# A change to a kernel

A Trainium2 kernel in raw Bass. Each change is traced through the code before it is run; then its result is given, and at the end why.

## The inputs

From the reference program:

~~~python
D_MODEL = 1024
BATCH = 1
SEQ = 512
DEPTH = 2
N_MIXERS = 2
N_META = 16
N_S5_LAYERS = (DEPTH + N_MIXERS - 1) // N_MIXERS
N_ATTN_LAYERS = DEPTH // N_MIXERS
S5_GROUP = 16
S5_GROUPS = D_MODEL // S5_GROUP
S5_STATE = 64
DT_MIN = 1e-3
DT_MAX = 1e-1
DA_HEADS = 8
DA_HEAD_DIM = D_MODEL // DA_HEADS // 2
DA_V_DIM = 2 * DA_HEAD_DIM
ROPE_THETA = 10000.0
Q_BLOCK = 128
D_FF = 256 * ((int(8 * D_MODEL / 3) + 255) // 256)
CONV_WIDTH = 3
EPS = 1e-6
kernel_name = "hybrid_s5_diffattn_convffn"
~~~

The reference program's inputs, by name, type and shape:

~~~text
x: float32 [1, 512, 1024]
meta_tokens: float32 [16, 1024]
norm_mix_gain: float32 [2, 1024]
norm_ffn_gain: float32 [2, 1024]
s5_a_re: float32 [1, 64, 64]
s5_a_im: float32 [1, 64, 64]
s5_log_dt: float32 [1, 64]
s5_b_re: float32 [1, 64, 64, 16]
s5_b_im: float32 [1, 64, 64, 16]
s5_c_re: float32 [1, 64, 16, 64]
s5_c_im: float32 [1, 64, 16, 64]
s5_d: float32 [1, 1024]
s5_w_glu: float32 [1, 1024, 2048]
s5_b_glu: float32 [1, 2048]
attn_w_qkv: float32 [1, 1024, 3072]
attn_lambda: float32 [1, 4, 64]
attn_subln_gain: float32 [1, 128]
attn_w_o: float32 [1, 1024, 1024]
ffn_w_up: float32 [2, 1024, 5632]
ffn_conv_w: float32 [2, 3, 5632]
ffn_conv_b: float32 [2, 5632]
ffn_w_down: float32 [2, 2816, 1024]
final_norm_gain: float32 [1024]
~~~

## The kernel

This version passes the check below. Parts that the changes do not touch are left out, as marked.

~~~python
import math
from contextlib import ExitStack
import numpy as np
import concourse.bass as bass
from concourse import mybir
F32 = mybir.dt.float32
F32R = mybir.dt.float32r
ACT = mybir.ActivationFunctionType
ALU = mybir.AluOpType
AX = mybir.AxisListType
P = 128
D = 1024
CT = D // P
META = 16
SEQ = 512
L = META + SEQ
# ... lines 17 to 21 left out
NK = L // T
BG = P // GC
NP, BQ = G // 2, BG // 2
HEADS, HD = 8, 64
LAMBDA_INIT = 0.8 - 0.6 * math.exp(-0.3 * 1)
CONV_W, CONV_B, GAIN_MIX, GAIN_FFN, B_GLU, SUBLN = 0, 264, 352, 368, 384, 400
PV_COLS = 401
U_GLU, U_UP0, U_DN0, U_QKV, U_WO, U_UP1, U_DN1, U_END = 0, 16, 60, 84, 108, 116, 160, 182
ALL = ((0, 264), (264, 264))
FROM12 = ((12, 258), (270, 258))
FROM16 = ((16, 256), (272, 256))
TILES = ((0, META),) + tuple((META + P * i, P) for i in range(SEQ // P))
NT = len(TILES)
NQ = NT - 1
NS = HEADS * NQ + 1
FIRST_STEP = (HEADS - 1) * NQ
def step_of(h, i):
    return h * NQ + i + (h == HEADS - 1)
def place_of(s):
    if s == FIRST_STEP:
        return HEADS - 1, NQ
    return (s // NQ, s % NQ) if s < FIRST_STEP else (HEADS - 1, s - 1 - FIRST_STEP)
# ... lines 44 to 55 left out
FREE = 1
MID = NK // 2
def shape_constants():
# ... lines 59 to 65 left out
    first_mask = np.where((k <= q) & (k // META == q // META), 0.0, 2.0 ** 100).astype(np.float32)
# ... lines 67 to 86 left out
def build(nc, inp, out):
    ds = bass.ds
    consts = nc.inline_tensor(shape_constants(), name="shape_constants").ap()
    ctx = ExitStack()
    with ctx:
# ... lines 92 to 100 left out
        hT = at("hT", [P, CT, L], F32)
# ... lines 102 to 129 left out
        qk0 = at("qk0", [P, 2 * HEADS, META], F32, offset=O_ACTH + 4 * L)
        O_VTOK = O_ACTH + 4 * L + 2 * HEADS * META
        vtok = at("vtok", [P, NT, D], F32, offset=O_VTOK)
        O_OT = O_VTOK + NT * D
        oH = at("oH", [P, CT, L], F32R, offset=O_OT)
        oL = at("oL", [P, CT, L], F32R, offset=O_OT + CT * L)
# ... lines 136 to 147 left out
        v0T = att("v0T", [P, HEADS, META])
        V0 = att("V0", [P, P])
        mask0 = att("mask0", [P, P])
        mask0B = att("mask0B", [P, P], mybir.dt.bfloat16)
        identB = att("identB", [P, P], mybir.dt.bfloat16)
        maskB = att("maskB", [P, P], mybir.dt.bfloat16)
        osq = att("osq", [P, P])
        ytok = at("ytok", [P, SEQ // P, D], F32, offset=O_HG)
        ysq = at("ysq", [P, 2, D // 2], F32, offset=O_HG + 4 * D)
        END = (229344 - WORDS0) // 4
        assert top[0] <= END, (top[0], END)
        ident, swap64, swap32, mask = (cst[:, i * P:(i + 1) * P] for i in range(4))
        sgn, nsgn = cst[:, 512:513], cst[:, 513:514]
        ps = ctx.enter_context(nc.psum_tensor("ps", [P, 8, 512], F32))
        def pspan(slot, spans):
            return ps[:, 2 * slot:2 * slot + 2, 0:spans[0][1]]
        def span(ap, spans):
            t0, w = spans[0]
            return ap[:, t0:t0 + 2 * w].rearrange("p (a b) -> p a b", a=2)
        ps_row = ps[:, :, :].rearrange("p b t -> p (b t)")
        def score_base(i):
            return (112, 640) if i == NQ - 1 else (0, 512)
        def score_row(i, c):
            b = score_base(i)[c]
            return ps_row[:, b:b + n_keys(i)]
        def score_rows(i):
            b0, b1 = score_base(i)
            return ps_row[:, b0:2 * b1 - b0].rearrange("p (c k) -> p c k", c=2)[:, :, 0:n_keys(i)]
        def probs_at(i):
            b = 2 * 512 + 384 if i == NQ - 1 else 3 * 512
            return ps_row[:, b:b + n_tiles(i) * P]
        def out_at(i):
            return ps[:, 3, 384:512] if i < 2 or i == NQ else ps[:, 2, 0:P]
        def turned(h):
            return ps[:, 2 if h < HEADS - 2 else (0, 3)[h - (HEADS - 2)]]
        vt = u[:, 0, 2:2 + L]
        def unit_bank(n):
# ... lines 185 to 192 stand in the diff
        w_used = sem("w_used")
        glu_w = inp["s5_w_glu"]
        qkv_w, wo_w = inp["attn_w_qkv"], inp["attn_w_o"]
        up_w, down_w = inp["ffn_w_up"], inp["ffn_w_down"]
        def cols(mat, c0, r0=0, nk=8):
            return mat[r0:r0 + nk * P, ds(c0, P)].rearrange("(k p) c -> p k c", p=P)
        def load_unit(sp, n, src, slot, nk=8):
            if not isinstance(n, int) or n >= 2:
                sp.wait_ge(w_lo, n - 1)
            sp.dma_start(raw[:, slot % 2, 0:nk, :], src).then_inc(raw_in[slot % 2], 16)
        def split_hi(act, n, slot, half, nk=8):
            act.wait_ge(raw_in[slot % 2], half * 16 + 16)
            if not isinstance(n, int) or n >= 4:
                act.wait_ge(w_used, n - 3)
            nc.scalar.activation(wH[:, slot, 0:nk], raw[:, slot % 2, 0:nk], ACT.Copy).then_inc(w_hi, 1)
        def split_lo(pool, n, slot, nk=8):
            pool.wait_ge(w_hi, n + 1)
            nc.gpsimd.tensor_tensor(wL[:, slot, 0:nk], raw[:, slot % 2, 0:nk], wH[:, slot, 0:nk].bitcast(F32),
                                    ALU.subtract).then_inc(w_lo, 1)
        def unit_products(pe, n, slot, bank, xH, xL, spans, kt0, nk, first, last, ready=None, done=True, k0=0):
            pe.wait_ge(w_hi, n + 1)
            pe.wait_ge(w_lo, n + 1)
            for k in range(nk):
                kt = kt0 + k
                if ready is not None:
                    ready(kt)
                for w, x, s0, s1 in ((wH, xH, True, False), (wH, xL, False, False), (wL, xH, False, True)):
                    for b, (t0, tw) in enumerate(spans):
                        mm = nc.tensor.matmul(ps[:, bank + b, 0:tw], w[:, slot, k0 + k, :], x[:, kt, t0:t0 + tw],
                                              start=first and k == 0 and s0,
                                              stop=last and k == nk - 1 and s1)
            if done:
                mm.then_inc(w_used, 1)
        O = [O_HG]
        def s5(name, shape, region, dt=F32):
# ... lines 228 to 355 left out
        h_new = [sem(f"h_new{i}") for i in range(4)]
# ... lines 357 to 383 left out
        rope_ps = sem("rope_ps")
# ... lines 385 to 387 left out
        v_set = sem("v_set")
# ... lines 389 to 400 left out
        o_set = sem("o_set")
# ... lines 402 to 434 left out
        def ffn_loads(sp, l):
            nu, nd = (U_UP0, U_DN0) if l == 0 else (U_UP1, U_DN1)
            with sp.Fori(0, FT // 2) as i:
                for c in range(4):
                    load_unit(sp, i * 4 + (nu + c), cols(up_w[l], i * (2 * P) + ((c % 2) * FF + (c // 2) * P)), c)
            if l == 1:
                rows = lambda kt: down_w[1][ds(kt * P, P), :].rearrange("p (k c) -> p k c", c=P)
                with sp.Fori(0, FT // 4) as i:
                    for c in range(4):
                        load_unit(sp, i * 4 + (nd + c), rows(i * 4 + c), c)
                for kt in range(FT - FT % 4, FT):
                    load_unit(sp, nd + kt, rows(kt), kt % 4)
                return
            with sp.Fori(0, 2) as i:
# ... lines 449 to 453 left out
        def _(sp):
# ... lines 455 to 480 left out
            for c, name in enumerate(("s5_c_re", "s5_c_im")):
# ... lines 482 to 506 left out
            for n in range(3 * HEADS):
                load_unit(sp, U_QKV + n, cols(qkv_w[0], (n % 3) * D + (n // 3) * P), n % 4)
                if n == 4:
                    sp.wait_ge(w_used, U_QKV)
                    sp.dma_start(mask0[:, :], consts[:, 514 + 2 * L:514 + 2 * L + P]).then_inc(mask0_in, 16)
            with sp.Fori(0, 2) as i:
                for c in range(4):
                    load_unit(sp, i * 4 + (U_WO + c), cols(wo_w[0], i * (4 * P) + c * P), c)
# ... lines 515 to 522 left out
        def _(pe):
            for s in (v_turned, ot_ps):
                pe.sem_inc(s, FREE)
# ... lines 526 to 652 left out
            def glu_part(n, k0, k1):
                bank = (4, 2, 0, 6)[n % 4]
                if k0 == 0:
                    pe.wait_ge(w_hi, n + 1)
                    pe.wait_ge(w_lo, n + 1)
# ... lines 658 to 663 left out
                    else:
                        pe.wait_ge(glu_free, n // 2 + FREE)
                for k in range(k0, k1):
                    if n == 0:
                        pe.wait_ge(z_lo, k + 1)
                    for w, x, s0, s1 in ((wH, actH, True, False), (wH, actL, False, False), (wL, actH, False, True)):
                        for b, (t0, tw) in enumerate(ALL):
                            mm = nc.tensor.matmul(ps[:, bank + b, 0:tw], w[:, n % 4, k, :], x[:, k, t0:t0 + tw],
                                                  start=k == 0 and s0, stop=k == 7 and s1)
                if k1 == 8:
                    mm.then_inc(w_used, 1)
# ... lines 675 to 677 left out
            for t, rows in enumerate((P, P, 96, 49)):
# ... lines 679 to 706 left out
            def hg_ready(i):
                def ready(kt):
                    pe.wait_ge(hg_hi[i], kt + 1)
                    pe.wait_ge(hg_lo[i], kt + 1)
# ... lines 711 to 722 left out
            def ffn(l, spans, spans_down):
                nu, nd = (U_UP0, U_DN0) if l == 0 else (U_UP1, U_DN1)
                def pair(p, q, first=False):
                    if not first:
                        pe.wait_ge(up_free[l], p + FREE)
                    for c in range(2):
                        if first and q and c:
                            pe.wait_ge(stat_sqrt[2 * l], 1)
                        unit_products(pe, p * 2 + (nu + c), 2 * q + c, 4 * (1 - q) + 2 * c, hgH, hgL, spans,
                                      0, 8, True, True)
                def first_pair():
                    for k0, nk in ((0, CT - 1), (CT - 1, 1)):
                        for c in range(2):
                            if l == 0 and c and k0 == 0:
                                pe.wait_ge(glu_sig, CT)
                            last = k0 + nk == CT
                            unit_products(pe, nu + c, c, 4 + 2 * c, hgH, hgL, spans, k0, nk, k0 == 0, last,
                                          hg_ready(2 * l) if c == 0 else None, last, k0)
                if l == 0:
                    pe.wait_ge(glu_free, CT + FREE)
# ... lines 743 to 745 left out
                with pe.Fori(0, FT // 2 - 1) as i:
# ... lines 747 to 751 left out
                pe.wait_ge(up_free[l], FT + FREE)
                with pe.Fori(0, 2) as i:
                    for m in range(4):
                        pe.wait_ge(h_new[1], (i * 4 + (m - 1) if m else i * 3) + FREE)
                        for kc in range(3):
                            def ready(kt):
                                pe.wait_ge(act_hi[l], kt + 1)
                                pe.wait_ge(act_lo[l], kt + 1)
# ... lines 760 to 762 left out
            def down_by_token():
                def residual(t):
                    for ct in range(CT):
                        nc.tensor.matmul(ps[:, 2 * t + ct // 4, (ct % 4) * P:(ct % 4 + 1) * P],
                                         hT[:, ct, META + t * P:META + (t + 1) * P], ident,
                                         is_transpose=True, start=ct % 4 == 0, stop=False)
                def products(kt, t, halves, last=False):
                    n = U_DN1 + kt
                    tok = slice(META + t * P, META + (t + 1) * P)
                    for x, ws in ((actH, (wH, wL)), (actL, (wH,))):
                        for w in ws:
                            for c in halves:
                                mm = nc.tensor.matmul(ps[:, 2 * t + c, :], x[:, kt, tok],
                                                      w[:, n % 4, 4 * c:4 * c + 4], start=False,
                                                      stop=last and w is ws[-1] and x is actL)
                    return mm
                def ready(kt):
                    pe.wait_ge(w_hi, U_DN1 + kt + 1)
                    pe.wait_ge(w_lo, U_DN1 + kt + 1)
                    pe.wait_ge(act_hi[1], kt + 1)
                    pe.wait_ge(act_lo[1], kt + 1)
                pe.wait_ge(up_free[1], FT + FREE)
                residual(2)
                residual(3)
                for kt in range(FT - 4):
                    ready(kt)
                    for t in (2, 3, 0, 1):
                        if kt == 0 and t == 0:
                            pe.wait_ge(up_free[1], FT + 1 + FREE)
                            residual(0)
                            residual(1)
                        mm = products(kt, t, range(2))
                    mm.then_inc(w_used, 1)
                for t in range(SEQ // P):
                    for halves in ((0, 1),) if t < SEQ // P - 1 else ((0,), (1,)):
                        for kt in range(FT - 4, FT):
                            if t == 0:
                                ready(kt)
                            mm = products(kt, t, halves, kt == FT - 1)
                        mm.then_inc(yd_ps, len(halves))
            def unit_part(n, k0, k1):
                if k0 == 0:
                    pe.wait_ge(w_hi, U_QKV + n + 1)
                    pe.wait_ge(w_lo, U_QKV + n + 1)
                    if n < 2:
                        pe.wait_ge(h_new[1], CT - 1 + n + FREE)
                    elif n > 2:
                        old = n - 3 if n < 5 else n - 2
                        if old % 3 < 2:
                            pe.wait_ge(rope_ps, 2 * (old // 3) + old % 3 + 1)
                        else:
                            pe.wait_ge(v_set, old // 3 + 1 + FREE)
                for k in range(k0, k1):
# ... lines 816 to 818 left out
                    for w, x, s0, s1 in ((wH, hgH, True, False), (wH, hgL, False, False), (wL, hgH, False, True)):
                        for b, (t0, tw) in enumerate(ALL):
                            mm = nc.tensor.matmul(ps[:, unit_bank(n) + b, 0:tw], w[:, n % 4, k, :], x[:, k, t0:t0 + tw],
                                                  start=k == 0 and s0, stop=k == 7 and s1)
                if k1 == 8:
                    mm.then_inc(w_used, 1)
            def v_transposes(h):
                pe.wait_ge(v_norm, h + 1 + FREE)
                bank = unit_bank(3 * h + 2)
                for t, (t0, tn) in enumerate(TILES):
                    o = ps[0:tn, bank + 1, 0:P] if t == 0 else ps[:, bank, (t - 1) * P:t * P]
                    mm = nc.tensor.transpose(o, vt[:, t0:t0 + tn], ident)
# ... lines 831 to 833 left out
            def scores(n):
# ... lines 835 to 839 left out
                if i == 0 or i == NQ:
                    pe.wait_ge(qk_set, 2 * h + 3 + FREE)
                if i == NQ - 1 and h >= 2:
                    pe.wait_ge(o_lo, h - 1 + FREE)
# ... lines 844 to 871 left out
            def turn_head(h):
                pe.wait_ge(on_set, h + 1)
                pe.wait_ge(o_lo, h + FREE)
                if h >= HEADS - 2:
                    pe.wait_ge(probs_set, NS)
# ... lines 877 to 881 left out
            def attend(n):
# ... lines 883 to 885 left out
                if n:
                    pe.wait_ge(o_set, n)
                else:
                    pe.wait_ge(v_set, 1 + FREE)
                pe.wait_ge(diff_set, n + 1)
                for t in range(n_tiles(i)):
                    k0 = TILES[t][0]
                    mm = nc.tensor.transpose(probs_at(i)[:, t * P:(t + 1) * P], Ab[:, k0:k0 + P], ident)
                mm.then_inc(pt_ps, 1)
                if n + 2 < NS:
                    scores(n + 2)
                if i == 0 and h >= 2:
                    turn_head(h - 2)
                if n == NS - 1:
                    turn_head(HEADS - 2)
                wo_parts(n, 0)
                if i == 0 and more:
                    unit_part(k_next, 0, 4)
                elif i == 1 and more:
                    unit_part(v_next, 0, 3)
                elif i == 2 and more:
                    unit_part(v_next, 5, 7)
                elif i == 3 and more_q:
                    unit_part(q_next, 1, 5)
                if i == 0 or i == NQ:
                    pe.wait_ge(v_set, h + 1 + FREE)
                if n == NS - 2:
                    pe.wait_ge(probs_set, NS)
                pe.wait_ge(at_set, n + 1)
                for t in range(n_tiles(i)):
                    values = V0[:, :] if i == NQ else vtok[:, t, h * P:(h + 1) * P]
                    mm = nc.tensor.matmul(out_at(i), AT[:, t, :], values, start=t == 0, stop=t == n_tiles(i) - 1)
                mm.then_inc(o_ps, 1)
                if i == 0 and more:
                    unit_part(k_next, 4, 8)
                elif i == 1 and more:
                    unit_part(v_next, 3, 5)
                elif i == 2 and more:
                    unit_part(v_next, 7, 8)
                    if more_q:
                        unit_part(q_next, 0, 1)
                elif i == 3 and more:
                    v_transposes(h + 1)
# ... lines 929 to 961 stand in the diff
                unit_part(1, 0, 1)
                stat_products(1)
                unit_part(1, 1, 8)
                unit_part(2, 0, 8)
                unit_part(3, 0, 3)
                v_transposes(0)
                pe.wait_ge(mask_set, 1)
                scores(0)
                unit_part(3, 3, 5)
                scores(1)
                unit_part(3, 5, 8)
                for n in range(NS):
                    attend(n)
# ... lines 975 to 998 stand in the diff
            qkv_attention()
            out_projection()
            ffn(1, FROM12, FROM16)
        @block.scalar
        def _(act):
            for s in (v_set,):
                act.sem_inc(s, FREE)
            for i, name in enumerate(("s5_a_re", "s5_a_im")):
                act.dma_start(an[:, i], inp[name][0].unsqueeze(1).broadcast_to([G, 2, NST])).then_inc(s_an, 16)
            act.wait_ge(ones_set, 1)
            nc.scalar.activation(lam_e[:, 0:1], eps_col, ACT.Exp)
            act.wait_ge(s_dt, 16)
            for e in range(2):
                ins = nc.scalar.activation(sm[64 * e:64 * e + 64, 1],
                                           dtb[64 * e:64 * e + 64].rearrange("p (q e) -> p q e", e=2)[:, :, e], ACT.Exp)
            ins.then_inc(pro_act_dt, 1)
            act.wait_ge(pro_dve_a, 1)
            nc.scalar.activation(sm[:, 2], sm[:, 9], ACT.Exp)
            nc.scalar.activation(rho[:, :], sm[:, 9], ACT.Exp, scale=8.0)
            act.wait_ge(pro_dve_a, 2)
            nc.scalar.activation(sm[:, 4], sm[:, 10], ACT.Sin)
            nc.scalar.activation(sm[:, 3], sm[:, 6], ACT.Sin).then_inc(pro_act_dt, 1)
            nc.scalar.activation(lam_e[:, 0:1], eps_col, ACT.Sqrt)
            def gather(b):
                act.wait_ge(xb_in[b % 2], (b // 2) * 32 + 32)
                if b:
                    act.wait_ge(u_ps, b)
                else:
                    act.wait_ge(xr_set, 1)
                for j in range(T):
                    ins = nc.scalar.activation(xg[:, :, T - 1 - j], xb[:, b % 2, j].rearrange("k (g c) -> k g c", g=BG),
                                               ACT.Copy, scale=ssq[:, 0, j:j + 1])
                ins.then_inc(xg_set, 1)
            def u_out(b):
                act.wait_ge(u_ps, b + 1)
# ... lines 1034 to 1046 left out
            def turn_out(b):
                act.wait_ge(xt_ps, b + 1)
                for h in range(2):
                    o = hT[:, b].rearrange("p (k j) -> p j k", j=T)[:, 4 * h:4 * h + 4]
# ... lines 1051 to 1167 left out
            def round_hg(i, ct, gain, new):
                act.wait_ge(h_new[new[0]], new[1] + FREE)
                nc.scalar.activation(hgH[:, ds(ct, 1)], hT[:, ds(ct, 1)], ACT.Copy,
                                     scale=PV[:, ds(gain, 1)]).then_inc(hg_hi[i], 1)
            def glu():
                split_hi(act, 3, 3, 1)
                with act.Fori(0, 4) as i:
                    for q in range(2):
# ... lines 1176 to 1178 left out
                        act.wait_ge(w_used, n + 2)
                        gate = ps[:, (2, 6)[q]:(2, 6)[q] + 2, 0:264]
                        nc.scalar.activation(span(cg, ALL), gate, ACT.Sigmoid,
                                             bias=PV[:, ds(i * 2 + (B_GLU + 8 + q), 1)]).then_inc(glu_sig, 1)
                        round_hg(0, i * 2 + q, i * 2 + (GAIN_FFN + q), (0, i * 2 + (q + 1)))
            def root(i):
                act.wait_ge(stat_ps[i], 1)
                nc.scalar.activation(span(sqt, ALL), ps[:, STAT[i]:STAT[i] + 2, 0:264], ACT.Sqrt, bias=eps_col,
                                     scale=1.0 / D).then_inc(stat_sqrt[i], 1)
            def ffn(l, spans, t0):
                nu, nd = (U_UP0, U_DN0) if l == 0 else (U_UP1, U_DN1)
                root(2 * l)
                with act.Fori(0, FT // 2) as i:
                    for q in range(2):
# ... lines 1193 to 1195 left out
                        nc.scalar.activation(cg[:, t0:], cg[:, t0:], ACT.Silu).then_inc(silu_set[l], 1)
                        act.wait_ge(act_set[l], i * 2 + (q + 1))
                        nc.scalar.activation(actH[:, ds(i * 2 + q, 1), t0:], cg[:, t0:].unsqueeze(1),
                                             ACT.Copy).then_inc(act_hi[l], 1)
                if l == 0:
                    with act.Fori(0, 2) as i:
# ... lines 1202 to 1223 left out
            def rope_swap(n):
                r = 2 * (n // 3) + n % 3
                act.wait_ge(w_used, U_QKV + n + 1)
                if r >= 2:
                    act.wait_ge(qk_set, r + FREE)
                turned_half = rope_at[r % 2][1]
                for q in range(4):
                    p = 32 * (q ^ 1)
                    ins = nc.scalar.activation(span(turned_half[32 * q:32 * q + 32], ALL),
# ... lines 1233 to 1237 left out
            def v_out(h):
                act.wait_ge(v_turned, h + 1 + FREE)
# ... lines 1240 to 1244 left out
                ins = nc.scalar.activation(vtok[0:META, 0:1, o], ps[0:META, b + 1:b + 2, 0:P], ACT.Copy)
                if h == HEADS - 1:
                    ins = nc.scalar.activation(V0[:, :], ps[:, b + 1, P:2 * P], ACT.Copy)
                ins.then_inc(v_set, 1)
# ... lines 1249 to 1256 left out
            def attend(n):
# ... lines 1258 to 1268 left out
                if n + 2 < NS:
                    exponentials(n + 2)
                if n == NS - 3:
                    head_root(HEADS - 2)
                if n == NS - 1:
                    head_out(HEADS - 2)
                act.wait_ge(o_set, n + 1)
# ... lines 1276 to 1291 left out
            def head_out(h):
                act.wait_ge(ot_ps, h + 1 + FREE)
                ins = nc.scalar.activation(oH[:, h, META:L], turned(h), ACT.Copy, scale=sub_gain)
                if h == HEADS - 2:
                    ins = nc.scalar.activation(oH[:, :, 0:META], first_row, ACT.Copy, scale=sub_gain)
                ins.then_inc(o_hi, 1)
            def qkv_attention():
                root(1)
                act.wait_ge(w_used, U_QKV)
# ... lines 1301 to 1311 left out
                for n in range(NS):
                    attend(n)
                act.wait_ge(qk_set, 2 * HEADS + 1 + FREE)
# ... lines 1315 to 1317 left out
            def out_projection():
                with act.Fori(0, 2) as i:
                    for m in range(4):
                        split_hi(act, i * 4 + (U_WO + 4 + m), m, i * 2 + (U_WO // 2 + 2 + m // 2))
                        round_hg(2, i * 4 + m, i * 4 + (GAIN_FFN + 8 + m), (2, i * 4 + (m + 1)))
            glu()
            ffn(0, ALL, 0)
# ... lines 1325 to 1328 left out
            ffn(1, FROM12, META)
        @block.vector
        def _(dve):
            V = nc.vector
            link = Chain(dve, dve_seq)
            def cmul(e, lk, o, a, b, t):
# ... lines 1335 to 1339 left out
                lk(e.tensor_tensor(o[1], t[2], t[3], ALU.add))
            for s in (glu_free, *up_free, *h_new, qk_set, v_norm, o_lo):
                dve.sem_inc(s, FREE)
# ... lines 1343 to 1361 left out
            link(V.tensor_scalar(sm[:, 12], sm[:, 11], 1.0 / TWO_PI, MAGIC, ALU.mult, ALU.add))
            link(V.tensor_scalar(sm[:, 13], sm[:, 12], MAGIC, None, ALU.subtract))
            link(V.scalar_tensor_tensor(sm[:, 14], sm[:, 13], -PI_A, sm[:, 11], ALU.mult, ALU.add))
            link(V.scalar_tensor_tensor(sm[:, 15], sm[:, 13], -PI_B, sm[:, 14], ALU.mult, ALU.add))
            link(V.scalar_tensor_tensor(sm[:, 14], sm[:, 13], -PI_C, sm[:, 15], ALU.mult, ALU.add))
            link(V.tensor_scalar(sm[:, 10], sm[:, 14], PI_MAX, -PI_MAX, ALU.min, ALU.max))
            link(V.scalar_tensor_tensor(sm[:, 15], sm[:, 10], -1.0, sm[:, 10], ALU.mult, ALU.max))
            V.tensor_scalar(sm[:, 6], sm[:, 15], -1.0, math.pi / 2, ALU.mult, ALU.add).then_inc(pro_dve_a, 1)
            V.tensor_reduce(mask16[:, :], ident.rearrange("p (g c) -> p c g", c=GC), AX.X, ALU.add).then_inc(mask16_set, 1)
# ... lines 1371 to 1383 left out
            V.tensor_tensor(sm[:, 21], sm[:, 18], sm[:, 19], ALU.add)
# ... lines 1385 to 1389 left out
            V.tensor_tensor(sm[:, 27], sm[:, 22], sm[:, 23], ALU.add)
# ... lines 1391 to 1401 left out
            link(V.tensor_tensor(FP2[:, :], FP2[:, :], fs[1], ALU.add))
# ... lines 1403 to 1425 left out
            def output_powers(b):
# ... lines 1427 to 1434 left out
                V.tensor_tensor(E[:, b % 2], E[:, b % 2], t, ALU.add).then_inc(e_set, 1)
# ... lines 1436 to 1458 left out
            def rotation_sums(b):
# ... lines 1460 to 1462 left out
                V.tensor_tensor(o2, o2, t2, ALU.add).then_inc(t_set, 1)
                dve.wait_ge(t_set, b + 1)
            def parts(t, k0=0, k1=NK):
                return t[:, :, k0:k1].rearrange("p (r q) k -> p r q k", r=2)
            def in_bank():
                return ps[:, 2:4, 0:4 * NK].rearrange("p r (q k) -> p r q k", q=BQ)
            def turns(t, b, k0, k1):
                return t[:, b % 2, :, k0:k1].unsqueeze(1).broadcast_to([P, 2, BQ, k1 - k0])
            def scan(b):
# ... lines 1472 to 1476 left out
                V.tensor_tensor(parts(rt1), turns(T1, b, 1, NK + 1), cells, ALU.mult).then_inc(v_read, 1)
                V.tensor_tensor(cells, turns(T2, b, 1, NK + 1), cells, ALU.mult).then_inc(v_read, 1)
                dve.wait_ge(v_read, 2 * b + 2)
                V.tensor_tensor(cells[:, 1], parts(rt1)[:, 0], cells[:, 1], ALU.add)
                link(V.tensor_tensor(cells[:, 0], parts(rt1)[:, 1], cells[:, 0], ALU.subtract))
                decays = R[:, b % 2].rearrange("p (r q) k -> p r (q k)", r=2)
                for r in range(2):
                    ins = V.tensor_tensor_scan(v[:, r], decays[:, r], v[:, r], 0.0, ALU.mult, ALU.add)
                ins.then_inc(z_scanned, 1)
                dve.wait_ge(z_scanned, b + 1)
            def states(b):
                w = NK - 1
                z = in_bank()[:, :, :, 0:w]
                V.tensor_tensor(parts(rt1, 0, w), turns(T1, b, 1, NK), z, ALU.mult)
                V.tensor_tensor(parts(rt2, 0, w), turns(T2, b, 1, NK), z, ALU.mult).then_inc(s_half, 1)
# ... lines 1492 to 1494 left out
                s, x, y = parts(Sst, 1, NK), parts(rt1, 0, w), parts(rt2, 0, w)
                V.tensor_tensor(s[:, 0], x[:, 1], y[:, 0], ALU.subtract)
                V.tensor_tensor(s[:, 1], x[:, 0], y[:, 1], ALU.add).then_inc(s_set, 1)
# ... lines 1498 to 1513 left out
            def split_gain(i, ct, gain, n):
                dve.wait_ge(hg_hi[i], n)
                V.scalar_tensor_tensor(hgL[:, ds(ct, 1)], hT[:, ds(ct, 1)], PV[:, ds(gain, 1)],
                                       hgH[:, ds(ct, 1)].bitcast(F32), ALU.mult, ALU.subtract).then_inc(hg_lo[i], 1)
            def glu():
# ... lines 1519 to 1521 left out
                with dve.Fori(0, 4) as i:
                    for q in range(2):
                        p = i * 2 + q
                        dve.wait_ge(glu_sig, p + 1)
                        V.scalar_tensor_tensor(span(cv, ALL), ps[:, (4, 0)[q]:(4, 0)[q] + 2, 0:264],
                                               PV[:, ds(i * 2 + (B_GLU + q), 1)], span(cg, ALL),
                                               ALU.add, ALU.mult).then_inc(glu_free, 1)
                        dve.wait_ge(glu_free, p + 2 + FREE)
                        V.tensor_tensor(hT[:, ds(p, 1)], hT[:, ds(p, 1)], cv[:, :].unsqueeze(1),
                                        ALU.add).then_inc(h_new[0], 1)
                        split_gain(0, p, i * 2 + (GAIN_FFN + q), p + 1)
            def ffn(l, spans, spans_down, t0):
# ... lines 1534 to 1538 left out
                dve.wait_ge(up_free[l], 1 + FREE)
                uin = [span(u[:, c, 2:2 + L], spans) for c in range(2)]
                c = (cg, cv)
                col = lambda i, k: PV[:, ds(i * 2 + k, 1)]
                with dve.Fori(0, FT // 2) as i:
                    link.enter(i, 6)
                    for q in range(2):
                        dve.wait_ge(w_used, i * 4 + (nu + 2 * q + 2))
                        V.tensor_tensor(uin[0], pspan(2 * (1 - q), spans), span(rstd, spans), ALU.mult)
                        V.tensor_tensor(uin[1], pspan(2 * (1 - q) + 1, spans), span(rstd, spans),
                                        ALU.mult).then_inc(up_free[l], 1)
                        dve.wait_ge(up_free[l], i * 2 + (q + 2) + FREE)
                        for k in range(2):
                            ins = V.tensor_scalar(c[k][:, t0:], u[:, k, 2 + t0:2 + L],
                                                  col(i, CONV_W + (3 * l + 2) * 2 * FT + k * FT + q),
                                                  col(i, CONV_B + l * 2 * FT + k * FT + q), ALU.mult, ALU.add)
                        link(ins)
                        for j in (1, 0):
                            for k in range(2):
                                ins = V.scalar_tensor_tensor(c[k][:, t0:], u[:, k, t0 + j:L + j],
                                                             col(i, CONV_W + (3 * l + j) * 2 * FT + k * FT + q),
                                                             c[k][:, t0:], ALU.mult, ALU.add)
# ... lines 1561 to 1564 left out
                        V.tensor_tensor(cg[:, t0:], cg[:, t0:], cv[:, t0:], ALU.mult).then_inc(act_set[l], 1)
                        dve.wait_ge(act_hi[l], i * 2 + (q + 1))
                        V.tensor_tensor(actL[:, ds(i * 2 + q, 1), t0:], cg[:, t0:].unsqueeze(1),
                                        actH[:, ds(i * 2 + q, 1), t0:].bitcast(F32), ALU.subtract).then_inc(act_lo[l], 1)
                link.leave(FT // 2)
                if l == 0:
                    with dve.Fori(0, 2) as i:
                        for m in range(4):
                            add_down(l, i * 4 + m, i * 12 + (nd + 3 * m + 3), m, spans_down)
                            split_gain(1, i * 4 + m, i * 4 + (GAIN_MIX + 8 + m), i * 4 + (m + 1))
                else:
                    dve.wait_ge(fgain_in, 16)
                    for t in range(SEQ // P):
# ... lines 1578 to 1580 left out
                        V.tensor_tensor(ytot[:, t:t + 1], ysum[:, t, 0:1], ysum[:, t, 1:2], ALU.add).then_inc(y_tot, 1)
# ... lines 1582 to 1586 left out
            def rope(n):
                h, j = n // 3, n % 3
                dve.wait_ge(rope_sw, 2 * h + j + 1)
                V.scalar_tensor_tensor(span(rope_at[j][0], ALL), pspan(unit_bank(n) // 2, ALL), 1.0 if j else -SCALE,
                                       span(cs[:, 0], ALL), ALU.mult, ALU.mult).then_inc(rope_ps, 1)
            def norm_v(h):
                dve.wait_ge(w_used, U_QKV + 3 * h + 3)
                dve.wait_ge(v_turned, h + FREE)
                V.tensor_tensor(v0T[:, h], ps[:, unit_bank(3 * h + 2), 0:META], rstd[:, 0:META], ALU.mult)
                V.tensor_tensor(span(vt, ALL), pspan(unit_bank(3 * h + 2) // 2, ALL), span(rstd, ALL),
# ... lines 1597 to 1600 left out
            def difference(n):
# ... lines 1602 to 1608 left out
                V.scalar_tensor_tensor(Ab[:, 0:nk], Pb[:, 1, 0:nk], ratio, Pb[:, 0, 0:nk],
                                       ALU.mult, ALU.add).then_inc(diff_set, 1)
                dve.wait_ge(diff_set, n + 1)
            def attend(n):
# ... lines 1613 to 1618 left out
                if n + 1 < NS:
# ... lines 1620 to 1624 left out
                if n + 2 < NS:
# ... lines 1626 to 1629 left out
                if n == NS - 1:
# ... lines 1631 to 1634 left out
                V.tensor_scalar(Ob[:, 0 if i == NQ else h % 2, i], out_at(i), inv[:, i, 0:1], None,
                                ALU.mult).then_inc(o_set, 1)
                if n == NS - 2:
# ... lines 1638 to 1640 left out
            def head_norm(h):
                dve.wait_ge(sub_root, h + 1)
                dve.wait_ge(o_set, step_of(h, NQ - 1) + 1 + (h == HEADS - 2))
                dve.wait_ge(ot_ps, h + FREE)
                nt = NQ + (h == HEADS - 2)
                link(V.reciprocal(hinv[:, 0:nt], hrt[:, 0:nt]))
                V.tensor_tensor(On[:, 0:nt], Ob[:, h % 2, 0:nt], hinv[:, 0:nt].unsqueeze(2).broadcast_to([P, nt, P]),
                                ALU.mult).then_inc(on_set, 1)
                dve.wait_ge(on_set, h + 1)
            def head_rest(h):
                dve.wait_ge(o_hi, h + 1)
                ins = V.scalar_tensor_tensor(oL[:, h, META:L], turned(h), sub_gain, oH[:, h, META:L].bitcast(F32),
                                             ALU.mult, ALU.subtract)
                if h == HEADS - 2:
                    ins = V.scalar_tensor_tensor(oL[:, :, 0:META], first_row, sub_gain, oH[:, :, 0:META].bitcast(F32),
                                                 ALU.mult, ALU.subtract)
                ins.then_inc(o_lo, 1)
            def qkv_attention():
                dve.wait_ge(stat_sqrt[1], 1)
                dve.wait_ge(cs_in, 16)
                link(V.reciprocal(rstd[:, :], sqt[:, :]))
                V.tensor_tensor(cs[:, :], cs[:, :], rstd[:, :].unsqueeze(1).broadcast_to([P, 2, L]),
                                ALU.mult).then_inc(qk_set, 1)
                dve.wait_ge(qk_set, 1 + FREE)
                dve.wait_ge(lam_exp, 1)
                link(V.tensor_tensor(nlam, lam_e[:, 1:2], lam_e[:, 0:1], ALU.subtract))
                link(V.tensor_scalar(nlam, nlam, LAMBDA_INIT, None, ALU.subtract))
                link(V.tensor_scalar(sub_gain, PV[:, SUBLN:SUBLN + 1], 1.0 - LAMBDA_INIT, None, ALU.mult))
                rope(0)
                rope(1)
                norm_v(0)
                maxima(0)
                difference(0)
                maxima(1)
                for n in range(NS):
                    attend(n)
# ... lines 1677 to 1690 stand in the diff
                V.tensor_tensor(h, h, pspan(2 + m % 2, spans), ALU.add).then_inc(h_new[1 + 2 * l], 1)
            glu()
            ffn(0, ALL, ALL, 0)
            dve.wait_ge(lam_in, 16)
            t = tiny[:, 384:512].rearrange("p (a b) -> p a b", a=2)
            l4 = lam.rearrange("p (a c b) -> p a c b", a=2, c=2)
            link(V.tensor_tensor(t, l4[:, :, 0], l4[:, :, 1], ALU.mult))
            V.tensor_reduce(lam_s, t, AX.X, ALU.add).then_inc(lam_sum, 1)
            qkv_attention()
            out_projection()
            ffn(1, FROM12, FROM16, META)
        @block.gpsimd
        def _(pool):
            V = nc.gpsimd
            link = Chain(pool, pool_seq)
            def cmul(o, a, b, t):
                V.tensor_tensor(t[0], a[0], b[0], ALU.mult)
                V.tensor_tensor(t[1], a[1], b[1], ALU.mult)
                V.tensor_tensor(t[2], a[1], b[0], ALU.mult)
                link(V.tensor_tensor(t[3], a[0], b[1], ALU.mult))
                V.tensor_tensor(o[0], t[0], t[1], ALU.subtract)
                link(V.tensor_tensor(o[1], t[2], t[3], ALU.add))
            tp = [tmpP[:, k * 256:(k + 1) * 256] for k in range(4)]
            pool.wait_ge(pro_act_dt, 2)
            src = sm[:, 3:5]
            V.memset(TA[:, 0, :, 0:1], 1.0)
            V.memset(TA[:, 1, :, 0:1], 0.0)
            V.memset(TB[:, 0, :, 0:1], 1.0)
            link(V.memset(TB[:, 1, :, 0:1], 0.0))
            for o in (pw[:, 0:2], pw[:, 2:4], TA[:, :, :, 1], TA[:, :, :, 2], TA[:, :, :, 4],
                      TB[:, :, :, 1], TB[:, :, :, 2], TB[:, :, :, 4]):
                sq = tp[0][:, 0:2 * NP].rearrange("p (a g) -> p a g", a=2)
                V.tensor_tensor(sq, src, src, ALU.mult)
                link(V.tensor_tensor(tp[1][:, 0:NP], src[:, 0], src[:, 1], ALU.mult))
                V.tensor_tensor(o[:, 0], sq[:, 0], sq[:, 1], ALU.subtract)
                link(V.tensor_tensor(o[:, 1], tp[1][:, 0:NP], tp[1][:, 0:NP], ALU.add))
# ... lines 1727 to 1750 left out
            def square(i, ct, n):
                pool.wait_ge(h_new[i], n + FREE)
                link(V.tensor_tensor(sqt[:, :].unsqueeze(1), hT[:, ds(ct, 1)], hT[:, ds(ct, 1)], ALU.mult))
                V.tensor_tensor(acc[:, :], acc[:, :], sqt[:, :], ALU.add).then_inc(sq_sum[i], 1)
                pool.wait_ge(sq_sum[i], n)
            def glu():
                for n in (2, 3):
                    split_lo(pool, n, n)
                pool.wait_ge(glu_free, 1 + FREE)
                with pool.Fori(0, 4) as i:
                    link.enter(i, 2)
                    for q in range(2):
                        for c in range(2):
                            split_lo(pool, i * 4 + (4 + 2 * q + c), 2 * q + c)
                        square(0, i * 2 + q, i * 2 + (q + 1))
                link.leave(4)
            def ffn(l):
                nu, nd = (U_UP0, U_DN0) if l == 0 else (U_UP1, U_DN1)
                if l == 0:
                    clear_sum(0)
                with pool.Fori(0, FT // 2) as i:
                    for c in range(4):
                        split_lo(pool, i * 4 + (nu + 4 + c), c)
                if l == 0:
                    with pool.Fori(0, 2) as i:
                        link.enter(i, 4)
                        for m in range(4):
                            for kc in range(3):
                                c = 3 * m + kc
                                split_lo(pool, i * 12 + (nd + 4 + c), c % 4, (8, 8, 6)[(c + 4) % 3] if c < 8 else 8)
                            square(1, i * 4 + m, i * 4 + (m + 1))
                    link.leave(2)
                if l == 1:
                    for c in range(FT - 4):
                        split_lo(pool, nd + 4 + c, c % 4)
            def clear_sum(i):
                pool.wait_ge(stat_ps[i], 1)
                link(V.memset(acc[:, :], 0.0))
            def rope(n):
                h, j = n // 3, n % 3
                straight, turned_half = rope_at[j]
                pool.wait_ge(rope_ps, 2 * h + j + 1)
                link(V.tensor_tensor(turned_half, turned_half, cs[:, 1], ALU.mult))
                V.tensor_tensor(qk[:, 2 * j + h % 2], straight, turned_half, ALU.add)
                V.tensor_tensor(qk0[:, j * HEADS + h], straight[:, 0:META], turned_half[:, 0:META],
                                ALU.add).then_inc(qk_set, 1)
# ... lines 1797 to 1804 stand in the diff
                        rope(0)
                        rope(1)
                    elif n > 1 and n % 3 == 1:
                        rope(n)
                    if n == 3 * HEADS - 2:
                        pool.wait_ge(diff_set, FIRST_STEP + 1)
                    split_lo(pool, U_QKV + 4 + n, n % 4)
                    if n and n % 3 == 0:
                        rope(n)
            def out_projection():
                with pool.Fori(0, 2) as i:
                    link.enter(i, 4)
                    for m in range(4):
                        split_lo(pool, i * 4 + (U_WO + 4 + m), m)
                        square(2, i * 4 + m, i * 4 + (m + 1))
                link.leave(2)
            glu()
            ffn(0)
            qkv()
            out_projection()
            ffn(1)
_INS = ["x", "meta_tokens", "norm_mix_gain", "norm_ffn_gain", "s5_a_re", "s5_a_im", "s5_log_dt", "s5_b_re", "s5_b_im",
        "s5_c_re", "s5_c_im", "s5_d", "s5_w_glu", "s5_b_glu", "attn_w_qkv", "attn_lambda", "attn_subln_gain",
        "attn_w_o", "ffn_w_up", "ffn_conv_w", "ffn_conv_b", "ffn_w_down", "final_norm_gain"]
def kernel(**inputs):
    import concourse.bacc as bacc
    from concourse.bass_utils import run_bass_kernel_spmd
    nc = bacc.Bacc("TRN2", target_bir_lowering=False, num_devices=1)
    arrays = {n: np.ascontiguousarray(inputs[n]) for n in _INS}
    aps = {n: nc.dram_tensor(n, a.shape, mybir.dt.from_np(a.dtype), kind="ExternalInput").ap()
           for n, a in arrays.items()}
    out = nc.dram_tensor("out", (1, SEQ, D), F32, kind="ExternalOutput").ap()
    build(nc, aps, out)
    r = run_bass_kernel_spmd(nc, [arrays], core_ids=[0])
    return r.results[0]["out"]
~~~

## The check

Each version is built for the chip and then run in the instruction-level simulator with its race detector on. The run must end, and the outputs must be finite and agree with the reference within bounds. A version can fail by a data race, a semaphore race, a deadlock, NaN or inf, wrong values, a read of memory that it has not written, or a refusal by the build. The simulator fills memory that was never written with NaN and refuses most reads of bytes that still belong to an earlier tile.

## Change 1, to the kernel above

~~~diff
--- before.py
+++ after.py
@@ -185,8 +185,8 @@
             return 2 if n == 2 else 4 + 2 * ((n + (n > 2)) % 2)
         rope_at = (cv[:, :], cg[:, :]), (sqt[:, :], u[:, 1, 2:2 + L])
         first_row = ps[:, 1, 0:P].rearrange("p (h q) -> p h q", q=META)
-        def wo_bank(n):
-            return (6, 4, 0, 2)[n % 4]
+        def wo_banks(n):
+            return ((0, 6), (1, 7), (2, 4), (3, 5), (6, 7), (4, 5), (0, 1), (2, 3))[n]
         raw_in = [sem(f"raw_in{i}") for i in range(2)]
         w_hi = sem("w_hi")
         w_lo = sem("w_lo")
@@ -929,33 +929,31 @@
                     if more_q:
                         unit_part(q_next, 5, 8)
                 wo_parts(n, 1)
-            parts = {(FIRST_STEP - 1, 0): (0, 0, 2), (FIRST_STEP - 1, 1): (0, 2, 3),
-                     (FIRST_STEP, 0): (0, 3, 4), (FIRST_STEP, 1): (0, 4, 5),
-                     (FIRST_STEP + 1, 0): (1, 0, 2), (FIRST_STEP + 1, 1): (1, 2, 3),
-                     (FIRST_STEP + 2, 0): (1, 3, 5), (FIRST_STEP + 2, 1): (0, 5, 6),
-                     (FIRST_STEP + 3, 0): (1, 5, 6)}
+            parts = {(FIRST_STEP - 1, 0): ((0, 0, 4),), (FIRST_STEP - 1, 1): ((0, 4, 6),),
+                     (FIRST_STEP, 0): ((1, 0, 2),), (FIRST_STEP, 1): ((1, 2, 4),),
+                     (FIRST_STEP + 1, 0): ((1, 4, 6), (2, 0, 2)), (FIRST_STEP + 1, 1): ((2, 2, 4),),
+                     (FIRST_STEP + 2, 0): ((2, 4, 6), (3, 0, 2)), (FIRST_STEP + 2, 1): ((3, 2, 4),),
+                     (FIRST_STEP + 3, 0): ((3, 4, 6),)}
             def wo_parts(n, late):
-                if (n, late) not in parts:
-                    return
-                unit, k0, k1 = parts[n, late]
-                if k0 == 0:
-                    pe.wait_ge(w_hi, U_WO + unit + 1)
-                    pe.wait_ge(w_lo, U_WO + unit + 1)
-                    if unit == 0:
-                        pe.wait_ge(rope_ps, 2 * (HEADS - 1) + 2)
-                    else:
-                        pe.wait_ge(v_set, HEADS + FREE)
-                wo_products(unit, range(k0, k1), ALL, start=k0 == 0)
-            def wo_products(unit, kts, spans, start=False, stop=False):
+                for unit, k0, k1 in parts.get((n, late), ()):
+                    if k0 == 0:
+                        pe.wait_ge(w_hi, U_WO + unit + 1)
+                        pe.wait_ge(w_lo, U_WO + unit + 1)
+                        if unit < 2:
+                            pe.wait_ge(rope_ps, 2 * (HEADS - 1) + 2)
+                        else:
+                            pe.wait_ge(v_set, HEADS + FREE)
+                    wo_products(unit, range(k0, k1), (1,))
+            def wo_products(unit, kts, sides):
                 for kt in kts:
                     pe.wait_ge(o_hi, kt + 1)
                     pe.wait_ge(o_lo, kt + 1 + FREE)
                     for w, x, s0, s1 in ((wH, oH, True, False), (wH, oL, False, False), (wL, oH, False, True)):
-                        for b, (t0, tw) in enumerate(spans):
-                            mm = nc.tensor.matmul(ps[:, wo_bank(unit) + b, 0:tw], w[:, unit % 4, kt, :],
+                        for b in sides:
+                            t0, tw = FROM12[b]
+                            mm = nc.tensor.matmul(ps[:, wo_banks(unit)[b], 0:tw], w[:, unit % 4, kt, :],
                                                   x[:, kt, t0:t0 + tw],
-                                                  start=start and kt == kts[0] and s0,
-                                                  stop=stop and kt == kts[-1] and s1)
+                                                  start=kt == 0 and s0, stop=kt == HEADS - 1 and s1)
                 return mm
             def qkv_attention():
                 unit_part(0, 0, 8)
@@ -975,24 +973,22 @@
             def out_projection():
                 last = HEADS - 1
                 pe.wait_ge(o_lo, last + FREE)
-                pe.wait_ge(w_hi, U_WO + 3)
-                pe.wait_ge(w_lo, U_WO + 3)
-                wo_products(2, range(5), ALL, start=True)
+                wo_products(0, range(last), (0,))
                 turn_head(last)
-                wo_products(2, range(5, last), ALL)
+                for n in range(4):
+                    wo_products(n, (last - 1,), (1,))
+                wo_products(1, range(last), (0,))
                 for n in range(2):
-                    wo_products(n, (last - 1,), ALL)
-                    wo_products(n, range(last - 1), ((0, META),))
-                for n in range(3):
-                    wo_products(n, (last,), ALL, stop=True).then_inc(w_used, 1)
-                for n in range(3, CT):
+                    wo_products(n, (last,), (0, 1)).then_inc(w_used, 1)
+                pe.wait_ge(o_set, NS)
+                for n in range(2, 4):
+                    wo_products(n, range(last), (0,))
+                    wo_products(n, (last,), (0, 1)).then_inc(w_used, 1)
+                for n in range(4, CT):
                     pe.wait_ge(w_hi, U_WO + n + 1)
                     pe.wait_ge(w_lo, U_WO + n + 1)
-                    if n == 3:
-                        pe.wait_ge(o_set, NS)
-                    else:
-                        pe.wait_ge(h_new[2], n - 3 + FREE)
-                    wo_products(n, range(HEADS), ALL, start=True, stop=True).then_inc(w_used, 1)
+                    pe.wait_ge(h_new[2], (2, 4, 4, 4)[n - 4] + FREE)
+                    wo_products(n, range(HEADS), (0, 1)).then_inc(w_used, 1)
                 pe.wait_ge(h_new[2], CT - 2 + FREE)
             glu()
             ffn(0, ALL, ALL)
@@ -1677,14 +1673,12 @@
                 head_norm(HEADS - 1)
                 head_rest(HEADS - 1)
             def out_projection():
-                with dve.Fori(0, 2) as i:
-                    for m in range(4):
-                        n = i * 4 + m
-                        dve.wait_ge(w_used, n + (U_WO + 1))
-                        V.tensor_tensor(span(hT[:, ds(n, 1)].rearrange("p a t -> p (a t)"), ALL),
-                                        span(hT[:, ds(n, 1)].rearrange("p a t -> p (a t)"), ALL),
-                                        pspan(wo_bank(m) // 2, ALL), ALU.add).then_inc(h_new[2], 1)
-                        split_gain(2, n, i * 4 + (GAIN_FFN + 8 + m), n + 1)
+                for n in range(CT):
+                    dve.wait_ge(w_used, U_WO + n + 1)
+                    h = span(hT[:, n], FROM12)
+                    a, b = wo_banks(n)
+                    V.tensor_tensor(h, h, ps[:, a:b + 1:b - a, 0:FROM12[0][1]], ALU.add).then_inc(h_new[2], 1)
+                    split_gain(2, n, GAIN_FFN + 8 + n, n + 1)
             def add_down(l, ct, used, m, spans):
                 dve.wait_ge(w_used, used)
                 h = span(hT[:, ds(ct, 1)].rearrange("p a t -> p (a t)"), spans)
@@ -1797,8 +1791,6 @@
             def qkv():
                 clear_sum(1)
                 pool.wait_ge(w_used, U_QKV)
-                V.memset(oH[:, :, 0:META].bitcast(F32), 0.0)
-                V.memset(oL[:, :, 0:META].bitcast(F32), 0.0)
                 V.memset(vtok[:, 0], 0.0).then_inc(v_zero, 1)
                 for n in range(3 * HEADS):
                     if n == 0:
~~~

### Trace

1. Hunks in order.
 - `wo_bank(n)` becomes `wo_banks(n)`, a pair of PSUM banks per unit: (0,6), (1,7), (2,4), (3,5), (6,7), (4,5), (0,1), (2,3).
 - `parts` is rescheduled. It runs side 1 only, in banks 6, 7, 4, 5, for units 0 to 3 and kt 0 to 5, over steps 27 to 31. `wo_parts` iterates over tuples and waits on `w_hi`, `w_lo`, `rope_ps` or `v_set`. `wo_products` takes sides of FROM12 instead of spans.
 - PE `out_projection` is reordered, with waits on `o_lo`, `o_set` and `h_new[2]`.
 - DVE `out_projection` is unrolled and adds columns 12..527 from a two-bank stepped slice.
 - Pool `qkv` loses the two memsets of `oH`/`oL` columns 0:16.

2. Do the removed memsets leave unwritten reads? Side 1 is `FROM12[1]` = (270, 258), columns 270..527, which `head_out`/`head_rest` write for each head through `META:L`. Side 0 covers 12..269, so it includes 12..15 of every head, head 7 too. Those columns are written by `oH[:, :, 0:META]` and `oL[:, :, 0:META]` at h == 6. PE reads side 0 only after `pe.wait_ge(o_lo, last + FREE)` = 8, which head_rest(6) brings (1 + 7). That closes it.

3. Bank reuse after attention. Unit 0 side 0 writes bank 0 (turned(6)) and unit 1 side 0 writes bank 1 (`first_row`). Both are read by head_out(6) and head_rest(6), behind o_lo 8. Unit 3 side 0 is bank 3, which is turned(7). Before it, `wo_products(n, (last,), (0, 1))` for n = 0 waits `o_lo` 9, so head_rest(7) is done. Bank 2 held out_at(3), and `pe.wait_ge(o_set, NS)` precedes unit 2's side 0. No conflict in these.

4. Banks 4 to 7 during attention. Unit 21 of QKV lies in 4/5, unit 22 in 6/7, unit 23 in 4/5. Wo units 0 and 1 use 6 and 7 behind rope_ps 16, which is the rope of unit 22. Units 2 and 3 use 4 and 5 behind v_set 9, which is v_out(7). The groups are in distinct banks, so one group's start flag clears no other group's bits.

5. Later reuse. Unit 4 (6,7) waits h_new[2] ≥ 3, so units 0 and 1 have been read. Units 5, 6 and 7 wait for 5, so 0 to 3 have been read. Units 4 to 7 keep the banks they had, so the final wait for 7 still frees 4..7 for the first pair of ffn(1). The DVE slice `a:b + 1:b - a` gives {0,6} for 0:7:6, {2,4} for 2:5:2 and {6,7} for 6:8:1, two banks each. It is float32 with one PSUM input, which is legal.

6. Do all heads exist when the early products ask for them? Constants: HEADS 8, NQ 4, NS 33, FIRST_STEP 28. Places: step 24 = (6,0), step 27 = (6,3), step 28 = (7,4), step 29 = (7,0), step 32 = (7,3).
 PE turns heads with `if i == 0 and h >= 2: turn_head(h - 2)`:
 - step 8 turns head 0;
 - step 20 turns head 3;
 - step 24 turns head 4;
 - step 28 has i = 4, so it turns none;
 - step 29 turns head 5;
 - step 32 (`n == NS - 1`) turns head 6;
 - `out_projection` turns head 7.

7. The first new part, (27, 0): ((0, 0, 4),), needs kt 0..3. The last of them asks o_hi ≥ 4 and o_lo ≥ 5, given by heads 0..3, which were turned by step 20. It proceeds.

8. The next, (27, 1): ((0, 4, 6),), runs kt 4 and 5. kt 4 asks o_hi ≥ 5 and o_lo ≥ 6, head 4, turned at step 24, which is satisfiable. kt 5 asks `pe.wait_ge(o_hi, kt + 1)` = 6, and o_lo ≥ 7. `o_hi` rises once per `head_out`, so 6 means head_out(5). That first does `act.wait_ge(ot_ps, h + 1 + FREE)` = 7. `ot_ps` starts at FREE = 1 from PE's `sem_inc`, and heads 0..4 turned bring it to 6. The seventh can come only from turn_head(5), which PE issues in attend(29).

9. Is there another turn of head 5 before that point? The increment inside `turn_head` is left out, but the two readers' counts (h + 1 + FREE in `head_out`, h + FREE in `head_norm`) fit one per head. The calls printed in `attend` are the ones in step 6. A cross-check: scores(32), issued in attend(30), waits `o_lo` ≥ `h - 1 + FREE` = 7, which is head 5, just after step 29. scores(27) waits for 6, head 4, after step 24. The schedule agrees. The removed table also kept kt 5 back: unit 0's kt 4 was at (28, 1), and its kt 5 came at (30, 1), after attend(29).

10. Can anything else release PE? In attend(27) it stops at the o_hi wait in `wo_parts(n, 1)`, the end of the step. Semaphore waits on one queue are met in program order, so attend(28) and attend(29) are never reached. ACT may run ahead, but head_out(5) lacks ot_ps 7. DVE's head_rest(5) waits `o_hi` ≥ 6. PE waits on ACT and ACT waits on PE's later transposes, a closed cycle on every schedule.

11. Remaining places. Unit 3 is now wanted at step 30 with w_hi ≥ 112. The ACT lines that split it are left out, so its timing is undecided. Pool splits units 110 and 111 behind diff_set 29, which PE has already passed by step 29. At (29, 0) unit 1's kt 5 sits right after turn_head(5), and whether ACT and DVE reach that head without more PE work is also in lines left out. Neither is reached.

12. Weighing. Memset removal, bank sharing, reuse waits and slices close. The certain fault is at attend(27) late: kt 5 of unit 0 is requested two steps before PE itself turns head 5. Nothing earlier in the run is disturbed by the change, so the forecast is that the run stops there as a deadlock.

Verdict before the run: it deadlocks (chance of passing: 3 in 100).

### Result

The version deadlocked.

~~~text
DeadlockException: Deadlock detected!
simulate(): machine quiescent with 10 timeline(s) still parked — deadlock:
  Core 0: ACT waits for DVE, DVE waits for PE, PE waits for ACT.
  The program has branches, so an instruction said to be still to come may never run.
  Core 0: ACT is stuck at I-8408 (Activation, kernel.py:1250): max_set (Sem220) is 30 and must be >= 31. DVE I-10106 (TensorReduce, kernel.py:1596) would add 1, but comes 7 instructions after I-10095, where DVE is stuck; 2 more instructions would add to it.
  Core 0: DVE is stuck at I-10095 (EventSemaphore, just before kernel.py:1614): pt_ps (Sem223) is 28 and must be >= 29. PE I-5520 (Matmult, kernel.py:893) would add 1, but comes 5 instructions after I-5514, where PE is stuck; 4 more instructions would add to it.
  Core 0: PE is stuck at I-5514 (EventSemaphore, just before kernel.py:954): o_hi (Sem231) is 5 and must be >= 6. ACT I-8414 (Activation, kernel.py:1290) would add 1, but comes 4 instructions after I-8408, where ACT is stuck; 2 more instructions would add to it.
  Core 0: PL is stuck at I-10917 (TensorTensor, kernel.py:210): w_hi (Sem102) is 112 and must be >= 113. ACT I-8463 (Activation, kernel.py:207) would add 1, but comes 28 instructions after I-8408, where ACT is stuck; 25 more instructions would add to it.
  Core 0: SP is stuck at I-1
~~~

## Trying a fix

Steps 8 to 10 found it: PE, at I-5514, needs `o_hi` 6 and has 5, before its own `turn_head(5)`. Kt 5 must follow that turn. `scores(32)` already waits `o_lo` 7, so (30, 0) onward is safe; unit 1's kt 5 at (29, 0) moves too.

~~~diff
--- before.py
+++ after.py
@@ -930,8 +930,9 @@
                         unit_part(q_next, 5, 8)
                 wo_parts(n, 1)
-            parts = {(FIRST_STEP - 1, 0): ((0, 0, 4),), (FIRST_STEP - 1, 1): ((0, 4, 6),),
+            parts = {(FIRST_STEP - 1, 0): ((0, 0, 4),), (FIRST_STEP - 1, 1): ((0, 4, 5),),
                      (FIRST_STEP, 0): ((1, 0, 2),), (FIRST_STEP, 1): ((1, 2, 4),),
-                     (FIRST_STEP + 1, 0): ((1, 4, 6), (2, 0, 2)), (FIRST_STEP + 1, 1): ((2, 2, 4),),
-                     (FIRST_STEP + 2, 0): ((2, 4, 6), (3, 0, 2)), (FIRST_STEP + 2, 1): ((3, 2, 4),),
+                     (FIRST_STEP + 1, 0): ((1, 4, 5), (2, 0, 2)), (FIRST_STEP + 1, 1): ((2, 2, 4),),
+                     (FIRST_STEP + 2, 0): ((2, 4, 6), (3, 0, 2)),
+                     (FIRST_STEP + 2, 1): ((0, 5, 6), (1, 5, 6), (3, 2, 4)),
                      (FIRST_STEP + 3, 0): ((3, 4, 6),)}
             def wo_parts(n, late):
~~~

Before step 30 only heads 0 to 4 are asked for, all turned by step 24. Every unit still gets kt 0 to 5 once, with kt 0 first. The stopped run had `w_hi` 112 and Pool at unit 112's split, so units 0 to 3 were ready. The remaining risk is the unrun tail: the reordered output projection and its stepped bank slices. Its waits count out, so a pass is expected. Chance of passing: 85 in 100.

The patched version passed the check.

The pass confirms that kt 5 had to leave step 27. The patch cures the fault: the products now follow the turn, and no wait changed. It gives up the early place of kt 5 for units 0 and 1, which moves to step 30. Moving unit 1's kt 5 was a precaution that no run tested alone. The patched version was not run on a chip.

## Why change 1 failed

An in-order queue cannot wait for a result whose producer needs work that the same queue issues later. `place_of` sets the order here: it puts the extra step (7, 4) at FIRST_STEP, before head 7's i = 0, so head 5 is turned one step later than the pattern of the earlier heads suggests. Without the extra step the turn would fall at step 28, which is still after the wait at step 27. In the run the cycle closed before `head_out(5)` was reached: ACT waited for `max_set` 31 from DVE, and DVE waited for `pt_ps` 29, which PE adds in attend(28). Before the change, `(FIRST_STEP + 2, 1): (0, 5, 6)` kept kt 5 behind that turn.

That a chip run would hang too is inferred (not run): a queue held at an unmet wait never reaches its own later instruction.

The trace in hindsight. The forecast was right, and steps 8 to 10 decided it.

Step 8's count of one `ot_ps` per turn rested on left-out lines in `turn_head`; the failing run fits it with `o_hi` at 5, but does not test it, because ACT stopped before `head_out(5)`. Of the changed accesses that steps 2 to 5 check, that run reached only unit 0's early products in bank 6. The patched version keeps the removed memsets, `wo_banks`, the reuse waits and the stepped slice of the DVE add, and it passed, so the check now bears those steps out.

Step 11's doubt about unit 3's split is settled: in the stopped run Pool was already waiting for the split after it. Its doubt about unit 1's kt 5 at step 29 stays open, because the patched version moves that product to step 30.

To carry over. When work is moved earlier in an in-order queue, check for each wait that it brings at which step that same queue issues the work its producer needs, directly or through other engines, counting any out-of-order step such as the extra one at FIRST_STEP.
